# A change to a kernel

A Trainium2 kernel in raw Bass. Each change is traced through the code before it is run; then its result is given, and at the end why.

## The inputs

From the reference program:

~~~python
D_MODEL = 1024
BATCH = 1
SEQ = 512
DEPTH = 2
N_MIXERS = 2
N_META = 16
EXPAND = 2
E_POOL = EXPAND * D_MODEL
POOL_WINDOWS = (2, 4, 8, 16)
N_POOL_GROUPS = len(POOL_WINDOWS)
POOL_GROUP_DIM = E_POOL // N_POOL_GROUPS
E_HGRN = EXPAND * D_MODEL
HGRN_HEAD_DIM = 128
N_HGRN_HEADS = E_HGRN // HGRN_HEAD_DIM
CHUNK = 64
PAD_FRONT = (-N_META) % CHUNK
N_POOL_LAYERS = (DEPTH + 1) // 2
N_HGRN_LAYERS = DEPTH // 2
EPS = 1e-6
N_Q_HEADS = 8
N_KV_HEADS = 2
HEAD_DIM = 64
ATTN_WIDTH = N_Q_HEADS * HEAD_DIM
KV_WIDTH = N_KV_HEADS * HEAD_DIM
WINDOW = 128
ATTN_BLOCK = 128
GMLP_GROUPS = 4
GMLP_GROUP_DIM = 128
GMLP_WIDTH = GMLP_GROUPS * GMLP_GROUP_DIM
CHUNK_2 = 128
SPLITS = (ATTN_WIDTH, KV_WIDTH, KV_WIDTH, ATTN_WIDTH,
          GMLP_WIDTH, GMLP_WIDTH, GMLP_WIDTH, D_MODEL, D_MODEL)
IN_WIDTH = sum(SPLITS)
ALPHA = (2 * DEPTH) ** 0.25
BETA = (8 * DEPTH) ** -0.25
LN_EPS = 1e-5
_drawn_inputs = setup_inputs
def setup_inputs(seed=0):
    out = dict(first_inputs(seed))
    for name, value in second_inputs(seed + 1).items():
        if name != "x":
            out[name + "_2"] = value
    return out
def setup_inputs(seed=0):
    import zlib
    import numpy as np
    out = dict(_drawn_inputs(seed))
    spreads = {}
    factors = {'b_in_2': 8.0,
     'attn_sinks_2': 200.0,
     'gmlp_ln_g_2': 53.878,
     'gmlp_ln_b_2': 50.789,
     'w_spatial_2': 3.029,
     'b_spatial_2': 53.983,
     'b_out_2': 2.807,
     'w_branch_attn_2': 4.01}
    for name, (base, spread) in spreads.items():
        noise = np.random.default_rng([zlib.crc32(name.encode()), seed]).standard_normal(out[name].shape)
        drawn = base * np.exp(spread * noise) if base else spread * noise
        out[name] = __import__('jax').numpy.asarray(drawn.astype(out[name].dtype))
    for name, factor in factors.items():
        out[name] = (out[name] * factor).astype(out[name].dtype)
    return out
~~~

## The kernel

This version passes the check below. Parts that the changes do not touch are left out, as marked.

~~~python
from contextlib import ExitStack
import concourse.bass as bass
from concourse import mybir
F32 = mybir.dt.float32
F32R = mybir.dt.float32r
I32 = mybir.dt.int32
ALU = mybir.AluOpType
ACT = mybir.ActivationFunctionType
AX_X = mybir.AxisListType.X
P = 128
D = 1024
KT = D // P
META = 16
SEQ = 512
# ... lines 15 to 17 left out
NG = 4
# ... lines 19 to 21 left out
CH = SEQ // P
# ... lines 23 to 39 left out
NW0, NW1, FNW, PSC, ONW, LBA, LBB, N_V1 = 0, 8, 16, 24, 40, 56, 72, 88
# ... lines 41 to 73 left out
A_ITERS, A_PIECES, A_UNITS = 2, 28, len(A_PLAN)
# ... lines 75 to 81 left out
PA, UA = 0, 0
# ... lines 83 to 90 left out
def program(nc, a, out):
    with ExitStack() as ctx:
        def sb(name, shape, dt=F32, where=ctx):
            return where.enter_context(nc.sbuf_tensor(name, shape, dt))
        def sem(name):
            return ctx.enter_context(nc.semaphore(name))
        acc = [ctx.enter_context(nc.psum_tensor(f"acc{s}", [P, 2, 512], F32)) for s in range(2)]
        aux = ctx.enter_context(nc.psum_tensor("aux", [P, 2, 512], F32))
        aux2 = ctx.enter_context(nc.psum_tensor("aux2", [P, 2, 512], F32))
# ... lines 100 to 117 left out
        vec1 = sb("vec1", [P, N_V1])
# ... lines 119 to 124 left out
        xn = [xns[:, s, :] for s in range(2)]
# ... lines 126 to 128 left out
        with ExitStack() as in_a:
# ... lines 130 to 150 left out
            pool_c = sb("pool_c", [P, NG, 20], where=in_a)
        with ExitStack() as in_b:
            fb, kb, gb = [], [], []
            q_second = sb("q_second", [P, 3, SEQ], where=in_b)
            for p in range(2):
                if p:
                    q_first = sb("q_first", [P, 3, SEQ], where=in_b)
                for bufs, name, w in ((fb, "fb", T), (kb, "kb", T), (gb, "gb", SEQ)):
                    if name == "gb" and p == 0:
                        ib = [sb(f"ib{x}", [P, T], where=in_b) for x in range(2)]
                    if name == "gb" and p == 1:
# ... lines 162 to 171 left out
            with ExitStack() as after_units:
                zh6 = sb("zh6", [P, 2, SEQ], F32R, where=after_units)
            sb("snb_room", [P, 2, T], where=in_b)
            ab = [sb(f"ab{x}", [P, CH, P], where=in_b) for x in range(2)]
            vb = sb("vb", [P, 2, SEQ + 32], where=in_b)
# ... lines 177 to 181 left out
            st = [sb(f"st{x}", [P, CH, P], where=in_b) for x in range(2)]
            og = [sq[x][:, 0:SEQ] for x in range(2)]
# ... lines 184 to 186 left out
            zl6 = sb("zl6", [P, 2, SEQ], F32R, where=in_b)
# ... lines 188 to 223 left out
        with ExitStack() as before_m:
# ... lines 225 to 230 left out
            sgc = [xn[0][:, 0:SEQ], rstd[:, 0:SEQ]]
# ... lines 232 to 262 left out
        uhi_ready, ulo_ready = sem("uhi_ready"), sem("ulo_ready")
        siga_ready, ga_ready = sem("siga_ready"), sem("ga_ready")
        zahi_ready, zalo_ready = sem("zahi_ready"), sem("zalo_ready")
# ... lines 266 to 271 stand in the diff
        kt_full, kt_ready = sem("kt_full"), sem("kt_ready")
        kv_full, st_ready = sem("kv_full"), sem("st_ready")
        o_full, o2_ready, on_ready, on_second = sem("o_full"), sem("o2_ready"), sem("on_ready"), sem("on_second")
        ot_turned, hm_ready, hr_ready = sem("ot_turned"), sem("hm_ready"), sem("hr_ready")
        zb_ready, zbhi_ready, zblo_ready = sem("zb_ready"), sem("zbhi_ready"), sem("zblo_ready")
# ... lines 277 to 300 left out
        passed = {"sp": sem("passed_sp"), "pool": sem("passed_pool"), "dve": sem("passed_dve")}
# ... lines 302 to 313 left out
        def split_hi(act, kind, m, landed, freed):
            act.wait_ge(raw_landed[(m // 2) % RAW], landed)
            if freed is not None:
# ... lines 317 to 326 left out
        def unit(pe, slot, kind, m, half, K, rhs, tokens, k_wait=None, mid=None, late=None):
            hi, lo = piece(whi, kind, m), piece(wlo, kind, m)
            cols = slice(128 * half, 128 * half + 128)
            parts = [(0, 0 if rhs is of_xc else META, SEQ)] if tokens == SEQ else [(0, 0, TH), (1, TH, TH)]
            for n, (bank, t0, w) in enumerate(parts):
                for k in range(K):
                    if n == 0 and k_wait is not None:
# ... lines 334 to 336 left out
                    if mid is not None and k == K // 2 - 1 and tokens == SEQ:
                        mid()
                    if late is not None and n == 1 and k == K // 2 - 1:
                        late()
                if mid is not None and n == 0 and tokens == T:
# ... lines 342 to 349 left out
        def weighted_hi(act, v, k, wcol):
            act.activation(xhi[:, k, :], h[:, k, :], ACT.Copy, scale=vec1[:, wcol + k:wcol + k + 1])\
               .then_inc(xhi_ready, 1)
        def weighted_lo(dve, v, k, wcol):
            dve.wait_ge(xhi_ready, 8 * v + k + 1)
            dve.scalar_tensor_tensor(out=xlo[:, k, :], in0=h[:, k, :], scalar=vec1[:, wcol + k:wcol + k + 1],
# ... lines 356 to 366 left out
        def x_turned(k):
            return (aux, aux2)[k % 4 // 2][:, k % 2, :]
# ... lines 369 to 381 left out
        k1 = xn
# ... lines 383 to 405 left out
        def mask_of(level):
            if level == 0:
                return masks[:, None, 0:P].to_broadcast([P, CH, P])
# ... lines 409 to 414 stand in the diff
        STEP_AT = dict(zip((0, 2, 4, 7, 9, 10, 11, 12, 14), range(STEPS)))
        def first_at(par, x):
            return par if x == 0 else 1 - par
        def first_bank(c, x):
            return (aux, aux2)[c // 2][:, x, :].rearrange("p (l t) -> p l t", l=2)
        def first_products(pe, par, x):
            l0 = first_at(par, x)
            both = qall[x][:, l0:l0 + 2, :]
            for c, n in [(c, n) for c in range(CH) for n in range(4)]:
                rows = slice(32 * n, 32 * n + 32)
                t0, col = P * c + 32 * n, P * (c % 2) + 32 * n
                mm = pe.matmul(first_bank(c, x)[rows, :, col:col + 32],
                               kb[par][x][:, META + t0:META + t0 + 32], both[:, :, t0:t0 + 32], start=True, stop=True)
            return mm
        def level_products(pe, level, par, x):
            m = 2 ** (level - 1)
            dst_of = (aux2 if level % 2 else aux)[:, x, :]
# ... lines 432 to 435 left out
            for c, n in [(c, n) for c in range(CH) for n in range(4)] if level <= MASKED else []:
                rows = slice(32 * n, 32 * n + 32)
                keys = k[:, META + P * c + 32 * n:META + P * c + 32 * n + 32]
                mov = q[:, P * c + 32 * n:P * c + 32 * n + 32]
# ... lines 440 to 445 stand in the diff
                def group_wait(x):
                    pe.wait_ge(q_step, q_after(pair, 2 * g, x))
# ... lines 448 to 454 stand in the diff
                        pe.wait_ge(k_copied, copied(pair, g - 1, x))
                        pe.wait_ge(sc_done, read(pair, g - 1, x))
# ... lines 457 to 461 left out
                elif g < GROUPS - 1:
# ... lines 463 to 471 left out
            for x in range(2):
                big, small = aux2[:, x, :], aux[:, x, :]
# ... lines 474 to 481 left out
                elif s == S_KV:
# ... lines 483 to 490 left out
                elif s == S_O:
                    pe.wait_ge(st_ready, 8 * pair + 4 * x + 4)
                    pe.wait_ge(q_step, q_after(pair, LEVELS, x))
                    for c in range(CH):
                        pe.matmul(small[:, P * c:P * c + P], ab[x][:, c, :], vt[x][:, c, :, :], start=True,
                                  stop=False)
                        mm = pe.matmul(small[:, P * c:P * c + P], qb[par][x][:, P * c:P * c + P],
                                       st[x][:, c, :], start=False, stop=True)
                    mm.then_inc(o_full, 1)
                else:
                    if z == "last" and x:
                        pe.wait_ge(on_second, 1)
                    else:
                        pe.wait_ge(on_ready, 1 + 2 * pair + x + 1)
                    for c in range(CH):
                        mm = pe.transpose(big[:, P * c:P * c + P], xn[x][:, P * c:P * c + P], ident[:, :])
                    mm.then_inc(ot_turned, 1)
                    if z == "last" and x == 0:
                        between()
        def b_vector_step(dve, s, pair, par, z=(zhib, zlob)):
            def scores_read(level, x):
                m = 2 ** (level - 1) if level else None
                src = (aux2 if level % 2 else aux)[:, x, :]
                if level < 2:
                    at = first_at(par, x) if level == 0 else 1 - first_at(par, x)
                    for c in (0, 2):
                        dst, read_of = ab[x][:, c:c + 2, :], first_bank(c, x)[:, at, :]
                        if level == 0:
                            done = dve.copy_predicated(dst, mask_of(0)[:, 0:2, :],
                                                       read_of.rearrange("p (c t) -> p c t", c=2))
                        else:
                            done = dve.copy_predicated(
# ... lines 523 to 525 left out
                elif level > MASKED:
                    for n in range(64 // m):
                        rows = slice(2 * m * n, 2 * m * n + m)
                        both = ab[x][rows, :, 2 * m * n + m:2 * m * (n + 1)]
                        both = both.rearrange("p (c odd) t -> p c odd t", odd=2)
                        for odd in range(2):
                            there = rows.start + m * odd
                            done = dve.tensor_copy(both[:, :, odd, :],
                                                   src[there:there + m, 0:2 * m].rearrange("p (c t) -> p c t", c=2))
                else:
                    dst = ab[x][:, :, :].rearrange("p c (b two m) -> p c b two m", two=2, m=m)[:, :, :, 1, :]
                    done = dve.copy_predicated(dst, mask_of(level),
                                               src[:, 0:256].rearrange("p (c b m) -> p c b m", c=CH, m=m))
                done.then_inc(sc_done, 1)
            def q_times(level, x):
# ... lines 541 to 544 left out
                blocks = at_level(x, par, m)[1][:, :, 0]
                src, dst = q_of(level, par, x), q_of(level + 1, par, x) if level < LEVELS else q_of(level, par, x)
                dve.tensor_tensor(second_halves(dst, m), second_halves(src, m),
                                  blocks.unsqueeze(2).to_broadcast([P, SEQ // (2 * m), m]), ALU.mult)\
                   .then_inc(q_step, 1)
            if s == S_VT:
# ... lines 551 to 554 left out
            elif s <= GROUPS:
# ... lines 556 to 567 left out
                        q_times(2 * g + 2, x)
                    scores_read(2 * g + 1, x)
            elif s == S_KV:
# ... lines 571 to 576 stand in the diff
                        dve.wait_ge(st_ready, 8 * pair + 4 * x + c + 1)
                        dve.scalar_tensor_tensor(out=st[x][:, c + 1, :], in0=st[x][:, c, :],
                                                 scalar=tb[x][128][:, c:c + 1],
                                                 in1=aux2[:, x, P * (c + 1):P * (c + 2)],
                                                 op0=ALU.mult, op1=ALU.add).then_inc(st_ready, 1)
            elif s == S_O:
                dve.wait_ge(o2_ready, 2 * pair + 2)
                dve.tensor_scalar(om[:, 8:16], om[:, 0:8], 1.0 / P, EPS, ALU.mult, ALU.add)\
                   .then_inc(hm_ready, 1)
                dve.wait_ge(hm_ready, 2 * pair + 1)
# ... lines 587 to 603 stand in the diff
                m = 2 ** (2 * g + 1)
                for x in range(2):
                    act.wait_ge(q_step, q_after(pair, 2 * g + 1, x))
                    act.activation(first_halves(q_of(2 * g + 3, par, x), m), first_halves(q_of(2 * g + 2, par, x), m),
                                   ACT.Copy).then_inc(q_copied, 1)
                lo = 0 if m < META else META
                for x in range(2):
                    act.wait_ge(k_step, k_after(pair, 2 * g + 1, x))
                    act.activation(second_halves(k_of(2 * g + 3, par, x)[:, lo:T], m),
                                   second_halves(k_of(2 * g + 2, par, x)[:, lo:T], m), ACT.Copy)\
                       .then_inc(k_copied, 1)
            elif s == S_KT:
                for x in range(2):
                    act.wait_ge(kt_full, 2 * pair + x + 1)
                    act.activation(kt[x][:, :, :], aux[:, x, 0:3 * P].rearrange("p (c d) -> p c d", c=3),
                                   ACT.Copy).then_inc(kt_ready, 1)
                    act.activation(ktm[x][0:META, :], aux[0:META, x, 3 * P:4 * P], ACT.Copy).then_inc(kt_ready, 1)
            elif s == S_O:
                for x in range(2):
                    act.wait_ge(o_full, 2 * pair + x + 1)
                    for c in range(CH):
                        done = act.activation(sq[x][:, P * c:P * c + P], aux[:, x, P * c:P * c + P],
                                              ACT.Square, accum_out=om[:, CH * x + c:CH * x + c + 1])
                    done.then_inc(o2_ready, 1)
                act.wait_ge(hm_ready, 2 * pair + 2)
                act.activation(om[:, 24:32], om[:, 16:24], ACT.Sqrt).then_inc(hr_ready, 1)
                act.wait_ge(hr_ready, pair + 1)
                for x in range(2):
                    for c in range(CH):
                        r = CH * x + c
                        done = act.activation(xn[x][:, P * c:P * c + P], aux[:, x, P * c:P * c + P], ACT.Copy,
                                              scale=om[:, 24 + r:25 + r])
                    done.then_inc(on_ready, 1)
            elif s == S_ON:
                for x in range(2):
                    act.wait_ge(zb_ready, 1 + 2 * pair + x + 1)
                    act.activation(z[0][:, 2 * par + x, :], og[x][:, :], ACT.Copy).then_inc(zbhi_ready, 1)
        def pair_units(i, part):
            if part == "first":
                return 0, UB, PB
            if part == "last":
                return 2 * NG - 1, U7, P7
# ... lines 646 to 673 left out
        for stage, index, kind, m, half, u in C_PLAN:
# ... lines 675 to 678 left out
        def c_slots():
            att = 0
            order = []
            for entry in C_PLAN:
                stage, index, kind, m, half, u = entry
                for q in range(4 if kind == "vg" else 1):
# ... lines 685 to 688 left out
                    elif att < len(ATT) and stage in ("za", "u", "vg", "zg", "ga", "gg"):
                        side.append(("att", att))
                        att += 1
                    elif att < len(ATT) + 3 and att >= len(ATT):
# ... lines 693 to 705 left out
        def load_chunk(sp, n, slot, src, kind, value):
            if not isinstance(value, int) or value > 0:
                wait_apart(sp, "sp", (lo_ready, value))
            w = 256 if kind == "k8" else 512
            sp.dma_start(raw[slot][:, :].rearrange("p (k n) -> p k n", n=w), src)\
# ... lines 711 to 721 left out
        def _(sp):
            def const(dst, src):
                sp.dma_start(dst, src).then_inc(const_landed, 16)
            def x_part(rows, cols, landed):
                sp.dma_start(xt[:, rows.start // P:rows.stop // P, cols],
                             a["x"][0][rows, cols].rearrange("(c p) n -> p c n", p=P)).then_inc(landed, 16)
            def first_chunk(k0, k1, landed):
                sp.dma_start(raw[0][:, 256 * k0:256 * k1].rearrange("p (k n) -> p k n", n=256),
                             w_in_a[:, k0:k1, 0:256]).then_inc(landed, 16)
            x_part(slice(2 * P, SEQ), slice(0, 2 * P), x_landed[0])
            sp.dma_start(ident[:, :], a["c_ident"]).then_inc(first_landed, 16)
            sp.dma_start(rows1[NW0:FNW, :], a["norm_w"].rearrange("l (k p) -> (l k) p", p=P))\
# ... lines 734 to 740 left out
            const(rows1[PSC:ONW, :], a["pool_scale"].rearrange("l (k p) -> (l k) p", p=P))
            const(rows1[ONW:LBA, :], a["hgrn_o_norm"].rearrange("l (k p) -> (l k) p", p=P))
# ... lines 743 to 745 left out
            for i in range(A_ITERS):
                n = 0
                for gg in range(2):
                    g = 2 * i + gg
                    srcs = [("k8", w_in_a[:, :, bass.ds(512 * g + 256 * c, 256)]) for c in range(2)]
                    srcs += [("k8", w_in_a[:, :, bass.ds(E + 512 * g + 256 * c, 256)]) for c in range(2)]
                    srcs += [("k4", w_grp[:, bass.ds(GT * g, GT), :])]
                    srcs += [("k4", w_out_a[:, bass.ds(GT * g, GT), 512 * c:512 * c + 512]) for c in range(2)]
                    for kind, src in srcs:
# ... lines 755 to 757 left out
                        if g == 0 and n == 1:
                            sp.wait_ge(x_landed[3], 16)
                        load_chunk(sp, n, n % 2, src, kind, PA + A_PIECES * i + 2 * n - 2 + CREDIT)
                        n += 1
            def load_pair(i, part):
                pair, _, before = pair_units(i, part)
                for n, col in enumerate((E, 0, 2 * E, 3 * E)):
                    load_and_turn(sp, n, n % 2, w_in_b[:, :, bass.ds(col + 256 * pair, 256)], "k8",
                               before + 2 * n - 2 + CREDIT)
            def load_out_b(g, before):
                for n in range(2):
                    load_and_turn(sp, n, n % 2, w_out_b[:, bass.ds(GT * g, GT), 512 * n:512 * n + 512], "k4",
                               before + 2 * n - 2 + CREDIT)
            def values_out(pair):
                sp.wait_ge(vb_ready, 4 * pair + 4)
                if pair:
                    sp.wait_ge(vt_landed, 80 * pair)
                sp.dma_start(v_turn[:, :, :], vb[:, :, :]).then_inc(vb_sent, 16)
            def values_in(pair):
                sp.wait_ge(vb_sent, 16 * pair + 16)
                if pair:
                    sp.wait_ge(o_full, 2 * pair)
                cols = v_turn.rearrange("(a p) x t -> p x a t", a=4)
                for b in range(4):
                    sp.dma_start(vts[32 * b:32 * b + 32, :, :, :], cols[:, :, :, P * b:P * b + P])\
# ... lines 783 to 788 stand in the diff
            steps += [("pair", NG - 2, "odd"), ("pair", NG - 2, "even"), ("pair", None, "last")]
            turn_at, count = {}, 0
            n_pair = 0
            for what, i, part in steps:
                count += 4 if what == "pair" else 2
                if what == "pair":
                    turn_at[count + (1 if part == "last" else 3)] = (values_out, n_pair)
                    turn_at[count + (2 if part == "last" else 4)] = (values_in, n_pair)
                    n_pair += 1
            loaded = 0
            def load_and_turn(sp, n, slot, src, kind, value):
                nonlocal loaded
                load_chunk(sp, n, slot, src, kind, value)
# ... lines 802 to 808 stand in the diff
                else:
                    load_out_b(i, PB + 24 + B_PIECES * i)
                if part == "first":
                    sp.wait_ge(xlo_ready, 16)
                    sp.dma_start(masks[:, :], a["c_masks"]).then_inc(mask_landed, 16)
            for g in (NG - 2, NG - 1):
                for n in range(2):
                    load_and_turn(sp, n, n % 2, w_out_b[:, GT * g:GT * (g + 1), 512 * n:512 * n + 512], "vg",
                                  (PO2 if g == NG - 2 else PO3) + 2 * n - 2 + CREDIT)
            sp.wait_ge(zblo_ready, 4 * NG - 2)
            sp.dma_start(fnw[:, :], a["final_norm_w"].rearrange("(o n) -> o n", o=1).to_broadcast([P, D]))\
              .then_inc(fnw_landed, 16)
            for i in range(DEPTH):
                chunks = []
                for stage, index, kind, m, half, u in C_PLAN:
# ... lines 824 to 829 left out
                    elif kind == "k4":
# ... lines 831 to 838 left out
                for n, (kind, src) in enumerate(chunks):
                    N = C_PIECES // 2 * i + n
                    if n == len(chunks) - 2:
                        sp.wait_ge(yalo_ready, 4 * i + 4)
                        sp.wait_ge(yglo_ready, 4 * i + 4)
                        sp.dma_start(lng, a["ln_g_2"][i:i + 1, :].to_broadcast([P, D])).then_inc(gb_landed, 16)
                        sp.dma_start(lnb, a["ln_b_2"][i:i + 1, :].to_broadcast([P, D])).then_inc(gb_landed, 16)
                    load_chunk(sp, N, N % 2, src, kind, PC + 2 * N - 2 + CREDIT)
            for c in range(CH - 1):
                sp.wait_ge(x_ready, 4 * DEPTH + c + 1)
                sp.dma_start(out[0][P * c:P * c + P, :], xr[:, c, :]).then_inc(out_sent, 16)
            for half in range(2):
                cols = slice(512 * half, 512 * half + 512)
                sp.wait_ge(x_ready, 4 * DEPTH + CH + half)
                sp.dma_start(out[0][P * (CH - 1):P * CH, cols], xr[:, CH - 1, cols]).then_inc(out_sent, 16)
            sp.wait_ge(out_sent, 16 * (CH + 1))
        @block.gpsimd
        def _(pool):
# ... lines 857 to 860 left out
            for k in range(1, KT):
# ... lines 862 to 864 left out
                pool.tensor_tensor(xn[0], sq[0] if k == 1 else xn[0], sq[k % 2], ALU.add).then_inc(sq_summed, 1)
# ... lines 866 to 870 left out
            with pool.Fori(0, NG) as i:
# ... lines 872 to 908 left out
        def _(pe):
# ... lines 910 to 931 left out
            def vectors():
                pe.wait_ge(const_landed, 16 * 6)
                pe.wait_ge(rstd_first, 2)
                pe.transpose(aux2[:, 0, 0:N_V1], rows1[:, :], ident[0:N_V1, 0:N_V1]).then_inc(vec_full, 1)
                pe.transpose(aux2[:, 1, 0:N_V2], rows2[:, :], ident[0:N_V2, 0:N_V2]).then_inc(vec_full, 1)
            def spread_inverse():
                pe.wait_ge(h_ready, KT)
                pe.wait_ge(diag_ready, 2)
                pe.matmul(aux2[:, 0, :], ones_d[:, :], diag[:, :, :].rearrange("p c t -> p (c t)"),
                          start=True, stop=True)
                pe.matmul(aux2[:, 1, 0:META], ones_d[0:META, :], diag_m[:, :], start=True, stop=True)\
# ... lines 943 to 1015 left out
            for i in range(A_ITERS):
                for u, (gg, stage, n, kind, m, half) in enumerate(A_PLAN):
# ... lines 1018 to 1034 left out
                    elif stage == "out":
# ... lines 1036 to 1040 left out
            def mean_squares():
                pe.wait_ge(sq_summed, KT - 1)
                for half in range(2):
                    mm = pe.matmul(aux[:, half, 0:TH], ones_d[:, :], xn[0][:, TH * half:TH * half + TH],
                                   start=True, stop=True)
                mm.then_inc(sq_used, 1)
            def b_pair(i, part, process):
                pair, u0, p0 = pair_units(i, part)
# ... lines 1049 to 1055 stand in the diff
                    pe.wait_ge(acc_done[x], pair_half(part, i) + j // 2)
                    pe.wait_ge(lo_ready, p0 + j + 1 + CREDIT)
                    first = part == "first" and j == 0
# ... lines 1059 to 1072 left out
            for i in range(NG - 2):
# ... lines 1074 to 1076 left out
            b_pair(NG - 2, "odd", (2 * NG - 4, 0))
            b_pair(NG - 2, "even", (2 * NG - 3, 1))
            b_pair(None, "last", (2 * NG - 2, 0))
            def g2_part(c, j):
# ... lines 1081 to 1086 left out
                for k in range(GT):
# ... lines 1088 to 1090 left out
                    if c == 2 and j == 0:
                        pe.wait_ge(zblo_ready, 4 * (NG - 2) + k + 1)
# ... lines 1093 to 1099 left out
            def g3_part(dst, c, j, tiles, first, last):
                for k in tiles:
                    m = 2 * j + k // 2
                    pe.wait_ge(lo_ready, PO3 + m + 1 + CREDIT)
                    pe.wait_ge(zblo_ready, 4 * (NG - 1) + k + 1)
                    zh, zl = (zh6[:, k, :], zl6[:, k, :]) if k < 2 else (zhib[:, k, :], zlob[:, k, :])
# ... lines 1106 to 1114 left out
            for s in range(STEPS):
# ... lines 1116 to 1118 left out
                if s != S_VT:
                    b_tensor_step(pe, s, 2 * NG - 1, 1, "last", lambda: g3_part(aux, 2, 0, (0, 1), True, False))
# ... lines 1121 to 1123 left out
            def turn(b, c):
                pe.wait_ge(x_ready, 4 * b + c + 1)
                pe.wait_ge(xtlo_ready, 4 * b + c)
                dst = aux2
# ... lines 1128 to 1147 left out
            def att_tensor(i, s):
                base = 16 * i
                for t in range(s - 6, s - 2) if s >= 6 and s % 4 == 2 else ():
# ... lines 1151 to 1154 left out
                    for kb_ in range(0 if b else 1, 2):
                        for x in range(2):
                            kv = (2 * p + x) // 4
                            mm = pe.matmul(aux2[HD * x:HD * x + HD, 1, P * b:P * b + P],
# ... lines 1159 to 1177 left out
                if 2 <= s < len(ATT) + 2:
# ... lines 1179 to 1182 left out
                    for x in range(2):
                        for kb_ in range(0 if b else 1, 2):
                            mm = pe.transpose(aux2[:, 0, P * (2 * x + kb_):P * (2 * x + kb_ + 1)],
# ... lines 1186 to 1322 left out
        def _(act):
            act.sem_inc(apt_ready, 1)
            act.sem_inc(on_ready, 1)
# ... lines 1326 to 1332 left out
            def row_squares(half, tiles):
                cols = slice(4 * P * half, 4 * P * half + 4 * P)
                act.wait_ge(x_landed[2 * half + 1], 16 if half else 32)
                for c in tiles:
                    if half and c < 2:
                        act.wait_ge(sx_ready, c + 1)
                    place = xsq[:, c, :] if c < 2 else (xn if half else sq)[c - 2][:, 0:4 * P]
                    act.activation(place, xt[:, c, cols], ACT.Square, accum_out=ss[:, c, half:half + 1])\
                       .then_inc(sx_ready, 1)
            def x_high(k):
                act.wait_ge(xt_turned, k + 1)
                act.activation(xhi[:, k, META:T], x_turned(k), ACT.Copy,
                               scale=vec1[:, NW0 + k:NW0 + k + 1]).then_inc(xhi_ready, 1)
# ... lines 1346 to 1381 left out
            act.activation(rstd[:, META:T], aux2[:, 0, :], ACT.Copy).then_inc(rstd_first, 1)
            act.activation(rstd[:, 0:META], aux2[:, 1, 0:META], ACT.Copy).then_inc(rstd_first, 1)
# ... lines 1384 to 1393 left out
            for i in range(A_ITERS):
                for u, (gg, stage, n, kind, m, half) in enumerate(A_PLAN):
# ... lines 1396 to 1413 left out
                    if stage == "out" and G == NG - 1:
# ... lines 1415 to 1422 left out
            def b_pair(i, part, process, after):
                pair, u0, p0 = pair_units(i, part)
                par = int(part in ("odd", "last"))
# ... lines 1426 to 1432 stand in the diff
                    side()
                    side()
# ... lines 1435 to 1446 left out
                    elif what == "q":
                        act.wait_ge(f_ready, 2 * pair + x + 1)
                        act.activation(sgb[x][:, 0:SEQ], qb[par][x][:, :], ACT.Sigmoid).then_inc(sgb_ready, 1)
                    elif what == "g":
                        act.wait_ge(qg_ready, 2 + 4 * pair + x + 1)
                        act.activation(sgb[x][:, 0:SEQ], gb[par][x][:, :], ACT.Sigmoid).then_inc(sgb_ready, 1)
# ... lines 1453 to 1462 left out
            with act.Fori(0, NG - 2) as i:
# ... lines 1464 to 1466 left out
            b_pair(NG - 2, "odd", (2 * NG - 4, 0), "k8")
            b_pair(NG - 2, "even", (2 * NG - 3, 1), "k8")
            b_pair(None, "last", (2 * NG - 2, 0, (zh6, zl6)), "vg")
            b_split(PO2, 3, "vg", U7 + 8)
            def last_norm_scalar():
                pair = 2 * NG - 1
                for x in range(2):
                    act.wait_ge(o_full, 2 * pair + x + 1)
                    for c in range(CH):
                        done = act.activation(sq[x][:, P * c:P * c + P], aux[:, x, P * c:P * c + P],
                                              ACT.Square, accum_out=om[:, CH * x + c:CH * x + c + 1])
                    done.then_inc(o2_ready, 1)
# ... lines 1479 to 1482 left out
                for c in range(CH):
                    done = act.activation(xn[1][:, P * c:P * c + P], aux[:, 1, P * c:P * c + P], ACT.Copy,
                                          scale=om[:, 24 + CH + c:25 + CH + c])
                done.then_inc(on_second, 1)
            for s in range(STEPS):
                if s in (1, 2):
                    c = 1 + s
                    act.wait_ge(ht_full, c - 1)
                    act.activation(xr[:, c, :].rearrange("p (j n) -> p j n", j=2), acc[c % 2][:, :, :],
                                   ACT.Copy).then_inc(acc_done[c % 2], 1)
# ... lines 1493 to 1498 stand in the diff
                if s in (3, 4):
                    for m in range(2):
# ... lines 1501 to 1504 left out
            def turned_hi(b, c):
                act.wait_ge(xt_full, 4 * b + c + 1)
                src = aux2
# ... lines 1508 to 1536 left out
            def att_scalar(i, s, between=None):
                base = 16 * i
                if 2 <= s < len(ATT) + 2:
# ... lines 1540 to 1546 left out
                    act.activation(pt[t % 4][:, :, :].rearrange("p (x k) q -> p x k q", x=2)[:, :, first:, :],
                                   aux2[:, 0, :].rearrange("p (x k q) -> p x k q", x=2, k=2)[:, :, first:, :],
                                   ACT.Copy).then_inc(apt_ready, 1)
                if between is not None:
# ... lines 1551 to 1562 left out
            for i in range(DEPTH):
# ... lines 1564 to 1567 left out
                def rows(dst, src):
# ... lines 1569 to 1571 left out
                rows(ws[:, :, :], a["w_spatial_2"].rearrange("l g t s -> t (l g) s")[:, 4 * i:4 * i + 4, :])
                rows(bvg[:, :], a["b_in_2"][i:i + 1, P * COL2["vg"]:P * COL2["vg"] + 512]
                     .to_broadcast([P, 512]))
                rows(gvg[:, :], row("gmlp_ln_g_2", 512))
                rows(bevg[:, :], row("gmlp_ln_b_2", 512))
                rows(bsp[:, :, :].rearrange("p g t -> p (g t)"),
                     a["b_spatial_2"].rearrange("l g t -> l (g t)")[i:i + 1, :].to_broadcast([P, 512]))
                rows(sinks[:, :], row("attn_sinks_2", 8))
                for (stage, index, kind, m, half, u), q, side in C_ORDER:
# ... lines 1581 to 1595 left out
                    elif stage in ("k", "v"):
# ... lines 1597 to 1604 left out
                    elif stage in ("za", "zg"):
                        act.activation(sgc[slot][:, :], psum, ACT.Sigmoid, bias=b).then_inc(sigc_ready, 1)
                    elif stage == "u":
                        act.activation(ug[:, n, :], psum, ACT.Gelu, bias=b).then_inc(acc_done[slot], 1)
                    elif stage in ("ga", "gg"):
# ... lines 1610 to 1620 left out
                    for what, s in side:
                        if what == "att":
                            att_scalar(i, s, vn_gelu if stage == "vg" and q == 3 else None)
                        elif what == "vtc":
                            act.wait_ge(vtc_full, i + 1)
                            act.activation(vtc[:, :, :], aux2[:, 0, :].rearrange("p (c d) -> p c d", c=CH),
                                           ACT.Copy).then_inc(vtc_ready, 1)
                        elif what == "mix":
                            act.wait_ge(yg_step, 1 + 12 * i + 3 * s + 3)
                            act.activation(ygh[:, s, :], xn[s % 2][:, 0:SEQ], ACT.Copy).then_inc(yghi_ready, 1)
# ... lines 1631 to 1661 left out
        def _(dve):
# ... lines 1663 to 1667 left out
            dve.tensor_copy(vec1[:, NW0:FNW], acc[0][:, 0, NW0:FNW]).then_inc(vec_ready, 1)
# ... lines 1669 to 1726 left out
            def bounds_first():
# ... lines 1728 to 1731 left out
                l0, l1 = vec1[:, LBA:LBA + NH], vec1[:, LBB:LBB + NH]
# ... lines 1733 to 1764 left out
            for i in range(A_ITERS):
                for u, (gg, stage, n, kind, m, half) in enumerate(A_PLAN):
                    G, slot = 2 * i + gg, u % 2
                    done = UA // 2 + (A_UNITS // 2) * i + u // 2 + 1
                    if stage != "out":
                        dve.wait_ge(lin_done, UA + A_UNITS * i + u + 1)
                    if stage == "v":
# ... lines 1772 to 1781 left out
                        dve.wait_ge(acc_done[slot], done)
# ... lines 1783 to 1803 left out
                    elif stage == "gate":
# ... lines 1805 to 1808 left out
                    elif stage == "grp":
# ... lines 1810 to 1814 left out
                        dve.scalar_tensor_tensor(out=halves(pz[slot][:, :]), in0=acc_all(slot),
                                                 scalar=vec1[:, bass.ds(PSC + GT * G + n, 1)],
                                                 in1=halves(ga[:, n, :]), op0=ALU.mult, op1=ALU.mult)\
                           .then_inc(acc_done[slot], 1)
                    else:
# ... lines 1820 to 1822 left out
                        if G == NG - 1 and n:
# ... lines 1824 to 1834 left out
                    if G == NG - 1 and stage == "out" and n == KT - 1:
                        weighted_lo(dve, 1, KT - 1, NW1)
                    if i == 0 and u == 4:
                        dve.wait_ge(vec_full, 3)
                        dve.tensor_copy(vec1[:, FNW:N_V1], aux2[:, 0, FNW:N_V1]).then_inc(vec_ready, 1)
                        dve.tensor_copy(vec2[:, :], aux2[:, 1, 0:N_V2]).then_inc(vec_ready, 1)
# ... lines 1841 to 1844 left out
            def b_pair(i, part, process, after, hold=False):
                pair, u0, p0 = pair_units(i, part)
                par = int(part in ("odd", "last"))
# ... lines 1848 to 1854 stand in the diff
                    what, x = PAIR_UNITS[j]
                    col = bass.ds(2 * pair + x, 1)
                    if what == "f":
# ... lines 1858 to 1863 left out
                    elif what == "i":
                        dve.wait_ge(acc_done[x], pair_half(part, i) + j // 2 + 1)
                        dve.transpose(vb[:, x, 0:SEQ].rearrange("p (b c j) -> p c b j", b=4, c=CH),
                                      ib[x][:, META:T].rearrange("p (c b j) -> p c b j", c=CH, b=4)).then_inc(vb_ready, 1)
                        dve.transpose(vb[:, x, SEQ:SEQ + 32], ib[x][:, 0:32]).then_inc(vb_ready, 1)
                    elif what in "qg":
                        dve.wait_ge(sgb_ready, 6 * pair + (3 if what == "q" else 5) + x)
                        dst = (qb if what == "q" else gb)[par][x]
# ... lines 1872 to 1876 left out
                for j, (what, x) in enumerate(PAIR_UNITS):
# ... lines 1878 to 1893 left out
                    else:
                        dst = (qb if what == "q" else gb)[par][x]
# ... lines 1896 to 1923 left out
            for i in range(NG - 2):
# ... lines 1925 to 1927 left out
            b_pair(NG - 2, "odd", (2 * NG - 4, 0), "k8")
            b_pair(NG - 2, "even", (2 * NG - 3, 1), "k8")
            finish_pair = b_pair(None, "last", (2 * NG - 2, 0, (zh6, zl6)), "vg")
            split_lo_at(PO2, 3, "vg")
            finish_pair()
            def last_norm_vector():
                pair = 2 * NG - 1
                for x in range(2):
# ... lines 1936 to 1941 left out
                    if x == 0:
                        dve.wait_ge(hr_ready, pair + 1)
                        for c in range(CH):
                            done = dve.tensor_scalar(xn[0][:, P * c:P * c + P], aux[:, 0, P * c:P * c + P],
                                                     om[:, 24 + c:25 + c], None, ALU.mult)
                        done.then_inc(on_ready, 1)
            for s in range(STEPS):
# ... lines 1949 to 1954 stand in the diff
                        split_lo_at(PO3, m + s - 3, "vg")
            def c_split_lo(M):
                split_lo(dve, C_KIND[M % C_PIECES], M, PC)
            def turned_lo(b, c):
                dve.wait_ge(xthi_ready, 4 * b + c + 1)
                src = aux2
# ... lines 1961 to 2015 left out
            def y_last(i, c):
                row = xr[:, c, 512:1024]
                for n, (src, cols) in enumerate(((aux[:, 1, 0:LAST], slice(0, LAST)),
                                                 (aux2[:, 0, 0:512 - LAST], slice(LAST, 512)))):
# ... lines 2020 to 2298 left out
~~~

## The check

Each version is built for the chip and then run in the instruction-level simulator with its race detector on. The run must end, and the outputs must be finite and agree with the reference within bounds. A version can fail by a data race, a semaphore race, a deadlock, NaN or inf, wrong values, a read of memory that it has not written, or a refusal by the build. The simulator fills memory that was never written with NaN and refuses most reads of bytes that still belong to an earlier tile.

## Change 1, to the kernel above

~~~diff
--- before.py
+++ after.py
@@ -266,6 +266,7 @@
         a_zero, m_zero = sem("a_zero"), sem("m_zero")
         sgb_ready, f_ready, k_ready = sem("sgb_ready"), sem("f_ready"), sem("k_ready")
         snb_ready, qg_ready = sem("snb_ready"), sem("qg_ready")
+        ot_blocks, ot_sent, ot_landed = sem("ot_blocks"), sem("ot_sent"), sem("ot_landed")
         vb_ready, vb_sent, vt_landed = sem("vb_ready"), sem("vb_sent"), sem("vt_landed")
         sc_full, sc_done, q_step, k_step = sem("sc_full"), sem("sc_done"), sem("q_step"), sem("k_step")
         tb_step, q_copied, k_copied = sem("tb_step"), sem("q_copied"), sem("k_copied")
@@ -409,6 +410,7 @@
             m = 2 ** (level - 1)
             cols = masks[:, P + 64 * (level - 1):P + 64 * level].rearrange("p (b m) -> p b m", m=m)
             return cols[:, None, :, :].to_broadcast([P, CH, 64 // m, m])
+        o_turn = nc.dram_tensor("o_turn", (P, 2, SEQ), F32).ap()
         v_turn = nc.dram_tensor("v_turn", (P, 2, SEQ + 32), F32).ap()
         S_VT, S_KT, S_KV, S_O, S_ON = 0, 1 + GROUPS, 2 + GROUPS, 3 + GROUPS, 4 + GROUPS
         STEPS = 5 + GROUPS
@@ -440,6 +442,9 @@
                 dst = dst_of[rows, 64 * c + 16 * n:64 * c + 16 * n + 16]
                 mm = pe.matmul(dst.rearrange("p (b m) -> p b m", m=m), keys, second_halves(mov, m), start=True, stop=True)
             return mm
+        turned_rows = vb[:, :, :].rearrange("p x t -> p (x t)")[:, 0:2 * SEQ]
+        def by_chunks(ap):
+            return ap.rearrange("p (c a i) -> p c a i", c=CH, a=4)
         def b_tensor_step(pe, s, pair, par, z=None, between=None):
             if 1 <= s <= GROUPS:
                 g = s - 1
@@ -448,7 +453,9 @@
                     if g == 0:
                         pe.wait_ge(k_ready, 1 + 2 * pair + x + 1)
                         pe.wait_ge(qg_ready, 2 + 4 * pair + x + 1)
-                        pe.wait_ge(zb_ready, 1 + 2 * pair)
+                        pe.wait_ge(zb_ready, 1 + 2 * (pair - par))
+                        if par:
+                            pe.wait_ge(ot_blocks, pair + 1)
                     else:
                         pe.wait_ge(q_copied, copied(pair, g - 1, x))
                         pe.wait_ge(k_step, k_after(pair, 2 * g, x))
@@ -571,6 +578,8 @@
                 for x in range(2):
                     if x == 0:
                         dve.wait_ge(tb_step, k_after(pair, LEVELS, 1))
+                        if par:
+                            dve.wait_ge(ot_sent, 16 * pair + 16)
                     dve.wait_ge(kv_full, 2 * pair + x + 1)
                     dve.tensor_copy(st[x][:, 0, :], aux2[:, x, 0:P]).then_inc(st_ready, 1)
                     for c in range(CH - 1):
@@ -587,17 +596,27 @@
                 dve.reciprocal(om[:, 16:24], om[:, 8:16]).then_inc(hm_ready, 1)
             elif s == S_ON:
                 for x in range(2):
-                    dve.wait_ge(ot_turned, 2 * pair + x + 1)
+                    if par:
+                        dve.wait_ge(ot_turned, pair + x)
+                        turned = by_chunks(aux2[:, x, :])
+                    else:
+                        dve.wait_ge(ot_landed, 32 * pair + 64)
+                        turned = turned_rows[:, SEQ * x:SEQ * x + SEQ].rearrange("p (a c i) -> p c a i", c=CH, a=4)
                     dve.wait_ge(qg_ready, 2 + 4 * pair + 2 + x + 1)
-                    dve.scalar_tensor_tensor(out=og[x][:, :], in0=aux2[:, x, :],
+                    dve.scalar_tensor_tensor(out=by_chunks(og[x][:, :]), in0=turned,
                                              scalar=vec1[:, bass.ds(ONW + 2 * pair + x, 1)],
-                                             in1=gb[par][x][:, :], op0=ALU.mult, op1=ALU.mult)\
+                                             in1=by_chunks(gb[par][x][:, :]), op0=ALU.mult, op1=ALU.mult)\
                        .then_inc(zb_ready, 1)
                 for x in range(2):
                     dve.wait_ge(zbhi_ready, 2 * pair + x + 1)
                     at = 2 * par + x
                     dve.tensor_tensor(z[1][:, at, :], og[x][:, :], z[0][:, at, :], ALU.subtract)\
                        .then_inc(zblo_ready, 1)
+        def outputs_blocks(dve, pair):
+            for x in range(2):
+                dve.wait_ge(on_ready, 1 + 2 * pair + x + 1)
+                dve.transpose(st[x].rearrange("p c d -> p (c d)").rearrange("p (b c i) -> p c b i", b=4, c=CH),
+                              by_chunks(xn[x][:, 0:SEQ])).then_inc(ot_blocks, 1)
         def b_scalar_step(act, s, pair, par, z=(zhib, zlob)):
             if 1 <= s < GROUPS:
                 g = s - 1
@@ -783,6 +802,18 @@
                       .then_inc(vt_landed, 16)
                 sp.dma_start(vtms[0:META, :, :].rearrange("p x (a j) -> p x a j", a=4), cols[0:META, :, :, SEQ:SEQ + 32])\
                   .then_inc(vt_landed, 16)
+            def outputs_out(pair):
+                sp.wait_ge(ot_blocks, pair + 2)
+                if pair:
+                    sp.wait_ge(ot_landed, 32 * pair)
+                for x in range(2):
+                    sp.dma_start(o_turn[:, x, :], st[x].rearrange("p c d -> p (c d)")).then_inc(ot_sent, 16)
+            def outputs_in(pair):
+                sp.wait_ge(ot_sent, 16 * pair + 32)
+                blocks = o_turn.rearrange("(a p) x n -> p x a n", a=4)
+                for b in range(4):
+                    sp.dma_start(turned_rows[32 * b:32 * b + 32, :].rearrange("p (x a n) -> p x a n", x=2, a=4),
+                                 blocks[:, :, :, P * b:P * b + P]).then_inc(ot_landed, 16)
             steps = [("pair", None, "first")]
             for i in range(NG - 2):
                 steps += [("pair", i, "odd"), ("pair", i, "even"), ("out", i, None)]
@@ -802,7 +833,11 @@
                 loaded += 1
                 if loaded in turn_at:
                     move, pair = turn_at[loaded]
+                    if move is values_in and pair % 2:
+                        outputs_out(pair - 1)
                     move(pair)
+                    if move is values_in and pair % 2:
+                        outputs_in(pair - 1)
             for what, i, part in steps:
                 if what == "pair":
                     load_pair(i, part)
@@ -1049,7 +1084,7 @@
                 slot = 0
                 def side():
                     nonlocal slot
-                    if process is not None and STEP_AT.get(slot, S_VT) != S_VT:
+                    if process is not None and STEP_AT.get(slot, S_VT) not in ((S_VT,) if process[1] else (S_VT, S_ON)):
                         b_tensor_step(pe, STEP_AT[slot], *process)
                     slot += 1
                 for j, (what, x) in enumerate(PAIR_UNITS):
@@ -1426,7 +1461,9 @@
                 slot = 0
                 def side():
                     nonlocal slot
-                    if process is not None and slot in STEP_AT:
+                    if process is not None and process[1] and slot == 6:
+                        b_scalar_step(act, S_ON, process[0] - 1, 0)
+                    if process is not None and slot in STEP_AT and (process[1] or STEP_AT[slot] != S_ON):
                         b_scalar_step(act, STEP_AT[slot], *process)
                     slot += 1
                 for j, (what, x) in enumerate(PAIR_UNITS):
@@ -1493,6 +1530,8 @@
                 if s == S_O:
                     last_norm_scalar()
                 else:
+                    if s == 2:
+                        b_scalar_step(act, S_ON, 2 * NG - 2, 0, (zh6, zl6))
                     b_scalar_step(act, s, 2 * NG - 1, 1)
                 if s == S_KV:
                     act.activation(spare[:, 1:2], ones_d[:, 0:1], ACT.Sqrt)
@@ -1848,7 +1887,11 @@
                 slot = 0
                 def side():
                     nonlocal slot
-                    if process is not None and slot in STEP_AT:
+                    if process is not None and process[1] and slot == 6:
+                        b_vector_step(dve, S_ON, process[0] - 1, 0)
+                    if process is not None and not process[1] and STEP_AT.get(slot) == S_ON:
+                        outputs_blocks(dve, process[0])
+                    elif process is not None and slot in STEP_AT:
                         b_vector_step(dve, STEP_AT[slot], *process)
                     slot += 1
                 def finish(j):
@@ -1949,6 +1992,8 @@
                 if s == S_O:
                     last_norm_vector()
                 else:
+                    if s == 2:
+                        b_vector_step(dve, S_ON, 2 * NG - 2, 0, (zh6, zl6))
                     b_vector_step(dve, s, 2 * NG - 1, 1)
                 if s in (3, 5):
                     for m in range(2):
~~~

### Trace

1. Hunks in order.
   - New semaphores `ot_blocks, ot_sent, ot_landed`.
   - New DRAM `o_turn` (P, 2, 512).
   - `turned_rows` is the first 1024 of vb's 2·544 = 1088 columns; `by_chunks` is a view.
   - PE group 0: the `zb_ready` wait becomes `1 + 2 * (pair - par)`, plus `ot_blocks` for odd pairs.
   - DVE S_KV: new `ot_sent` wait.
   - DVE S_ON: `ot_turned` is recounted, and even pairs read `turned_rows`.
   - `outputs_blocks` transposes xn into st.
   - SP gains `outputs_out` and `outputs_in`, called around `values_in` of odd pairs.
   - PE skips S_ON for even pairs.
   - ACT and DVE run an even pair's S_ON at slot 6 of the next odd pair, or at s == 2 in the tail.

2. Do the values land in the right place? `outputs_blocks` turns 32×32 blocks: st[32q+r, 128a+32c+i] = xn[32q+i, 128c+32a+r]. The source is token 128c+32q+i, channel 32a+r. `outputs_out` copies this to o_turn rows 32q+r. `outputs_in` takes columns `P * b` onward, so b is the channel block, and gives turned_rows[32b+r, 512x+128q+32c+i]. The read `"p (a c i) -> p c a i"` puts a = q at out column 128c+32q+i, which is the token. Channel and token both match, and `by_chunks(gb)` uses the same index. The map closes.

3. Operands. The DVE transpose has the same pattern as the passing `vb` one (three free dims, 32×32 blocks). `scalar_tensor_tensor` has three tensors of [128, 4, 4, 32]. For odd pairs only in0 is PSUM; for even pairs all tensors are SBUF and start at partition 0. The DMA destinations take partitions from dim 0 only and stay inside columns 0..1023. The DMAs touch DRAM and SBUF only, never PSUM.

4. Counts.
   - `ot_blocks`: 2 per even pair. `outputs_out` waits pair+2: 2, 4, 6, 8. PE waits pair+1 for pairs 1, 3, 7: 2, 4, 8.
   - `ot_sent`: two DMAs of 16. `outputs_in(0)` waits 32, `outputs_in(2)` 64. DVE at pairs 1, 3, 7 waits 32, 64, 128.
   - `ot_landed`: four DMAs of 16. DVE waits 64, 128, and 256 for pair 6. `outputs_out(2)` waits 64.
   - `ot_turned`: only odd pairs now. Pair 1 waits 1, 2; pair 3 waits 3, 4; pair 7 waits 7, 8.
   All agree.

5. Can a partial DMA count meet a wait? The Trainium skill's DMA page warns that two DMAs in flight on one semaphore can fill each other's count. Here each wait is for the full sum of the batch, and the next batch starts only after `ot_blocks` from a later DVE step, which follows the DVE waits on the earlier batch. No later increment can stand in.

6. st. PE last reads st of pair 0 at S_O. ACT passes `o_full`, then raises `on_ready`, on which `outputs_blocks(0)` waits before writing. The next writer is `st[x][:, 0, :]` in S_KV of pair 1, behind `ot_sent` ≥ 32 at x == 0, which covers both DMAs. Closed.

7. vb. `outputs_in(0)` runs after `values_in(1)`, which waited `vb_sent` ≥ 32, so pair 1's values have left vb. DVE reads at slot 6 after `ot_landed`. The next vb writer is DVE itself at the "i" units of pair 2. Are these after slot 6, unit 3? PAIR_UNITS is not printed. The loads go E, 0, 2E, 3E; `sgb_ready` numbers q at 3 and g at 5, so f precedes q and g is later. The exact place of "i" is hidden, so no fault can be shown. If "i" is at units 4 and 5, they come behind the landed wait, and DVE's waits on `zbhi_ready` in S_ON cover its own reads of vb.

8. gb, og, z. S_ON of pair 0 reads gb[0] at slot 6 of the block that loads pair 2, also par 0. The g chunk is loaded last (3E) and its sigmoids are numbered last, so the overwrite comes after slot 6. og is sq. ACT's S_O of pair 0 wrote sq before `on_ready`; ACT's S_O of pair 1 writes it again after `o_full`, which depends on st from DVE after slot 6. zhib[0:2] is written later than before, in the same pair order, so `zb_ready` and `zblo_ready` keep their meaning. zh6 shares room with `snb_room`, used by the units, and its write moves later.

9. PE group 0 of pair 1. `zb_ready` ≥ 1 and `ot_blocks` ≥ 2. Even outputs no longer sit in aux2, and `ot_blocks` implies `on_ready`, so ACT's aux reads ended. PE itself waited `st_ready` after the KV reads of aux2. Pair 2 waits `zb_ready` ≥ 5, so pair 1's aux2 reads are done. xn is also `k1`; its writer on gpsimd is left out. If it follows `sc_full` it follows `ot_blocks`; the printed lines do not show a conflict.

10. Deadlock through SP? `outputs_out(0)` waits for slot 14 of the block loading pair 1. SP has by then issued all four chunks of pair 2, and nothing earlier in that block needs more. `outputs_out(0)` is just before `values_in(1)`. `outputs_in(0)` needs only `ot_sent`. In the tail, `values_in(7)` follows the second out chunk, and `ot_blocks` ≥ 8 comes inside the "last" block. No cycle.

11. Tail at s == 2. ACT first copies xr behind `ht_full`, then waits `zb_ready` 14 and 15; DVE waits `zbhi_ready` 13 and 14. Correction to any smaller count: 1 + 12 + x + 1 is 14 and 15, and the starting credit is 1. Does PE need DVE's s == 2 before it can supply `ht_full`? PE group 1 needs q after level 2 and `sc_done` of group 0, both from s == 1. `g3_part` needs `zblo_ready` 13 and 14; the printed call sits at S_ON of pair 7. SP's wait for 14 comes after the chunk loads. This closes on the printed lines; whether xr overlays vb is in left-out lines.

12. Weighing: the counts, the index map and the buffer turns all hold. The riskiest new access is the landing of `outputs_in` in vb, ordered by `vb_sent` before it and `ot_landed` 32·pair+64 after it. Remaining doubt lies in the unseen gpsimd waits and overlays. The forecast is a pass.

Verdict before the run: it passes the check (chance of passing: 73 in 100).

### Result

The version was refused by the build.

~~~text
AssertionError: scalar_tensor_tensor: in0 lowers to [[1088, 128], [32, 4], [128, 4], [1, 32]], which has 3 free dimensions of more than one element; the compiler back end takes at most two besides the partition dimension (contiguous dimensions merge: slice or rearrange the operand so that they do, or issue one scalar_tensor_tensor per outer index) (the compiler back end: "ScalarTensorTensor instruction requires 2D or 3D inputs")
  line 1969, in _: held = b_pair(i, "even", (2 * i + 1, 1), "k4", True)
  line 1921, in b_pair: side()
  line 1891, in side: b_vector_step(dve, S_ON, process[0] - 1, 0)
  line 606, in b_vector_step: dve.scalar_tensor_tensor(out=by_chunks(og[x][:, :]), in0=turned,
~~~

## Trying a fix

The build refuses `in0` of the `scalar_tensor_tensor` in S_ON. For an even pair `turned` reads a row of vb (pitch 1088) whose columns are ordered (a c i), in the order c, a, i: steps 32, 128, 1 and counts 4, 4, 32. Neither neighbouring pair merges, because 4 steps of 128 make 512 and not 32, and 32 elements do not reach 128. Three free dimensions remain and two are allowed. The change's `rearrange("p (a c i) -> p c a i", ...)` set it off. `og`, `gb` and the odd pair's PSUM bank are read in storage order, so each merges to 512 columns. One instruction per chunk c leaves `in0` with [128, 4], [1, 32]. Reordering at the landing would instead cut the DMA runs to 32 elements. `zb_ready` must still rise once per x, after the fourth chunk.

~~~diff
--- before.py
+++ after.py
@@ -604,8 +604,11 @@
                         turned = turned_rows[:, SEQ * x:SEQ * x + SEQ].rearrange("p (a c i) -> p c a i", c=CH, a=4)
                     dve.wait_ge(qg_ready, 2 + 4 * pair + 2 + x + 1)
-                    dve.scalar_tensor_tensor(out=by_chunks(og[x][:, :]), in0=turned,
-                                             scalar=vec1[:, bass.ds(ONW + 2 * pair + x, 1)],
-                                             in1=by_chunks(gb[par][x][:, :]), op0=ALU.mult, op1=ALU.mult)\
-                       .then_inc(zb_ready, 1)
+                    for c in range(CH):
+                        done = dve.scalar_tensor_tensor(out=by_chunks(og[x][:, :])[:, c, :, :],
+                                                        in0=turned[:, c, :, :],
+                                                        scalar=vec1[:, bass.ds(ONW + 2 * pair + x, 1)],
+                                                        in1=by_chunks(gb[par][x][:, :])[:, c, :, :],
+                                                        op0=ALU.mult, op1=ALU.mult)
+                    done.then_inc(zb_ready, 1)
                 for x in range(2):
                     dve.wait_ge(zbhi_ready, 2 * pair + x + 1)
~~~

Each of the four instructions has at most two free dimensions in every operand, and together they write the same 512 columns. The increment sits on the last one of an in-order queue, as the kernel already does in `scores_read`, so every `zb_ready` count stays. No memory is added. The remaining risk is a fault that the refusal hid: waits of the left-out gpsimd code on `xn`, or overlays with vb and `st`. A pass is the likelier outcome. Chance of passing: 69 in 100.

The patched version failed with a data race.

~~~text
RaceCondition: Single-core race (core 0)
WRITE(xr) without proper synchronization with prior op READ(gb00) which is DVE instruction #1021, but this WRITE is only synchronized with DVE instructions through #1010.
Prior Instruction I-16953 : DVE TensorScalarPtr wait:S[qg_ready]>=29 out=[dt.float32@sqs_set:[[1056, 128], [1, 128]]] in=[dt.float32@vb_set:[[1088, 128], [128, 4], [1, 32]], dt.float32@vec1_set+52:[[88, 128], [1, 1]], dt.float32@gb00_set:[[512, 128], [1, 128]]] op0=AluOpType.mult reverse0=False op1=AluOpType.mult reverse1=False apply_transpose=False is_tensor_scalar_addr=False is_scalar_tensor_tensor=True is_tensor_tensor_scan=False negate_second_output=False 
[cut]
~~~

### A second try, on top of the first

The first fault is gone: the build passed, and a race that it hid now shows. The read is DVE #1021. `qg_ready` ≥ 29 = 2 + 24 + 2 + 0 + 1 names pair 6, x = 0, and without offsets in vb it is c = 0: the tail's S_ON at s == 2, reading `gb[0][0]` (gb00). The writer's line is cut. It is likely ACT's copy into `xr` at s == 1 or 2, which waits only for `ht_full`. `xr` overlays gb00, and the change moved that read from the "last" block into the tail. ACT must see `zb_ready` 15 before its first copy. Running both S_ON calls at the start of s == 1, ACT's ahead of the copy, gives that. A wait alone at s == 1 would make ACT wait on DVE's next step.

~~~diff
--- before.py
+++ after.py
@@ -1526,4 +1526,6 @@
                 done.then_inc(on_second, 1)
             for s in range(STEPS):
+                if s == 1:
+                    b_scalar_step(act, S_ON, 2 * NG - 2, 0, (zh6, zl6))
                 if s in (1, 2):
                     c = 1 + s
@@ -1534,6 +1536,4 @@
                     last_norm_scalar()
                 else:
-                    if s == 2:
-                        b_scalar_step(act, S_ON, 2 * NG - 2, 0, (zh6, zl6))
                     b_scalar_step(act, s, 2 * NG - 1, 1)
                 if s == S_KV:
@@ -1996,5 +1996,5 @@
                     last_norm_vector()
                 else:
-                    if s == 2:
+                    if s == 1:
                         b_vector_step(dve, S_ON, 2 * NG - 2, 0, (zh6, zl6))
                     b_vector_step(dve, s, 2 * NG - 1, 1)
~~~

ACT now waits for `zb_ready` 14 and 15 before either copy, so the reads of `gb[0]` and vb are ordered before both writes of `xr`. No count changes. DVE's S_ON needs only `ot_landed`, `qg_ready` and ACT's `zbhi_ready`, none of which follows from the copies, so no cycle appears. The landing follows `values_in(7)`. The risk is another overlay in left-out lines, or a different writer behind the cut. Chance of passing: 73 in 100.

The patched version passed the check.

The check's pass confirms both cures; the patched version was not run on a chip. The loop also splits odd pairs, whose operands merge and did not need it. The writer's line is cut and the layout of `xr` is in left-out lines, so that ACT's copy is the writer is inferred, and which of its two copies raced is not shown. "ACT must see `zb_ready` 15 before its first copy" is therefore more than the message shows: it names one read of gb00 at x = 0, and only a copy that overwrites read bytes must wait. The patch puts ACT's `S_ON` ahead of both copies.

## Why change 1 failed

The first rule comes from the build's message: this instruction takes at most two free dimensions after contiguous ones merge. Before the change, every operand was a flat run of 512 columns, so the rule was met.

The second rule is that of any shared memory: a new writer on another engine needs a wait that covers the last reader of the bytes it reuses. Before the change, `S_ON` of the last even pair ran in the "last" block, ahead of the whole tail in DVE's program order. ACT's `S_ON` of that pair ran there too, so its waits for `zb_ready` 14 and 15 came before both copies into `xr`. The move into the tail put ACT's wait on `zb_ready` behind both copies into `xr`.

On a chip. The build refuses this version, so no program exists and nothing reaches a chip.

The trace in hindsight. Step 3 went wrong. It wrote that "`scalar_tensor_tensor` has three tensors of [128, 4, 4, 32]" and then checked only memory and start partition. Its only precedent for three free dimensions was the `vb` transpose, a different instruction.

Step 2 had already quoted the deciding view, `"p (a c i) -> p c a i"`, but used it only to map tokens. Writing down its steps there would have shown that nothing merges.

Step 8 weighed the reuse of `gb` only against the units that load a later pair. Step 11 described the copy into `xr` before `S_ON` and asked whether `xr` overlays vb, but did not ask the same of `gb`.

The recounted semaphore values in steps 4 and 11 agree with the code. Step 12 placed the riskiest access in the landing of `outputs_in` and never weighed the operand form. Its claim that "the buffer turns all hold" was false for `gb` in the tail; its doubt about unseen overlays was justified.

To carry over. When a change permutes an operand of `scalar_tensor_tensor`, write the step and count of every free dimension, merge those that are contiguous, and check that at most two remain. A transpose that takes three does not show that this instruction does. When a change moves a read later, check each tensor it reads against every later writer of the same memory.
